# Modulation prologue: half the row tiles of the last two chunks move to column-tiled row matmuls on the tensor engine, with matching changes to the vector engine's share

A Trainium2 kernel in raw Bass, reviewed for correctness before it was run.

## The reference

~~~python
import jax, jax.numpy as jnp
from jax import lax
import numpy as np
D_MODEL = 2048
BATCH = 1
SEQ = 256
DEPTH = 1
ATTN_HEADS = 8
ATTN_HEAD_DIM = 128
ATTN_WIDTH = ATTN_HEADS * ATTN_HEAD_DIM
DILATED_PATTERNS = ((128, 1), (512, 4), (2048, 16))
Q_BLOCK = 128
ROPE_THETA = 500000.0
ROT_DIM = ATTN_HEAD_DIM // 4
HGRN_HEADS = 8
HGRN_EXPAND = 128
HGRN_HEAD_V = 128
HGRN_KEY_WIDTH = HGRN_HEADS * HGRN_EXPAND
HGRN_VAL_WIDTH = HGRN_HEADS * HGRN_HEAD_V
HGRN_CHUNK = 64
MIX_WIDTH = ATTN_WIDTH + HGRN_VAL_WIDTH
IN_WIDTH = 3 * ATTN_WIDTH + 2 * HGRN_KEY_WIDTH + 2 * HGRN_VAL_WIDTH
D_FF = 5632
CONV_WIDTH = 3
N_MOD = 6
EPS = 1e-6
kernel_name = "hybrid_dilated_swa_hgrn2_convffn_adaln"
def rms_norm(x, w):
    xf = x.astype(jnp.float32)
    y = xf * lax.rsqrt(jnp.mean(xf * xf, axis=-1, keepdims=True) + EPS)
    return y.astype(x.dtype) * w
def partial_rotary(x, positions):
    inv_freq = 1.0 / (ROPE_THETA ** (jnp.arange(0, ROT_DIM, 2, dtype=jnp.float32) / ROT_DIM))
    ang = positions.astype(jnp.float32)[..., None] * inv_freq
    cos = jnp.cos(ang)[:, :, None, :]
    sin = jnp.sin(ang)[:, :, None, :]
    xf = x[..., :ROT_DIM].astype(jnp.float32)
    x1, x2 = xf[..., : ROT_DIM // 2], xf[..., ROT_DIM // 2:]
    rot = jnp.concatenate([x1 * cos - x2 * sin, x2 * cos + x1 * sin], axis=-1).astype(x.dtype)
    return jnp.concatenate([rot, x[..., ROT_DIM:]], axis=-1)
def dilated_window_attention(q, k, v):
    B, S, H, Dh = q.shape
    nblk = S // Q_BLOCK
    scale = Dh ** -0.5
    qb = q.reshape(B, nblk, Q_BLOCK, H, Dh).transpose(1, 0, 2, 3, 4)
    def one_block(args):
        blk, q_blk = args
        t = blk * Q_BLOCK + jnp.arange(Q_BLOCK, dtype=jnp.int32)
        outs, lses = [], []
        for (w, d) in DILATED_PATTERNS:
            j = jnp.arange(w // d + 1, dtype=jnp.int32)
            idx = t[:, None] - d * j[None, :]
            valid = idx >= 0
            idxc = jnp.maximum(idx, 0)
            kg = jnp.take(k, idxc, axis=1)
            vg = jnp.take(v, idxc, axis=1)
            s = jnp.einsum('bqhd,bqjhd->bhqj', q_blk, kg).astype(jnp.float32) * scale
            s = jnp.where(valid[None, None], s, -jnp.inf)
            lse = jax.nn.logsumexp(s, axis=-1)
            p = jnp.exp(s - lse[..., None])
            outs.append(jnp.einsum('bhqj,bqjhd->bqhd', p.astype(v.dtype), vg).astype(jnp.float32))
            lses.append(lse)
        wmix = jax.nn.softmax(jnp.stack(lses, axis=0), axis=0)
        wmix = wmix.transpose(0, 1, 3, 2)[..., None]
        return jnp.sum(wmix * jnp.stack(outs, axis=0), axis=0).astype(q.dtype)
    o = lax.map(one_block, (jnp.arange(nblk, dtype=jnp.int32), qb))
    return o.transpose(1, 0, 2, 3, 4).reshape(B, S, H * Dh)
def hgrn2(q, f_logit, i, g, lb, gnorm_w):
    B, S, _ = q.shape
    H, K, V, C = HGRN_HEADS, HGRN_EXPAND, HGRN_HEAD_V, HGRN_CHUNK
    n = S // C
    f = lb + (1.0 - lb) * jax.nn.sigmoid(f_logit.astype(jnp.float32))
    log_f = jnp.log(f)
    kk = 1.0 - f
    qf = jax.nn.silu(q.astype(jnp.float32)) * (K ** -0.5)
    vf = i.astype(jnp.float32)
    def to_chunks(a, dim):
        return a.reshape(B, n, C, H, dim).transpose(1, 0, 3, 2, 4)
    qc, kc, lc, vc = to_chunks(qf, K), to_chunks(kk, K), to_chunks(log_f, K), to_chunks(vf, V)
    causal = jnp.tril(jnp.ones((C, C), dtype=bool))[:, :, None]
    def step(state, inp):
        q_c, k_c, l_c, v_c = inp
        b = jnp.cumsum(l_c, axis=2)
        decay = jnp.exp(jnp.where(causal, b[:, :, :, None, :] - b[:, :, None, :, :], -jnp.inf))
        a = jnp.einsum('bhtk,bhsk,bhtsk->bhts', q_c, k_c, decay)
        o = (jnp.einsum('bhtk,bhkv->bhtv', q_c * jnp.exp(b), state)
             + jnp.einsum('bhts,bhsv->bhtv', a, v_c))
        b_last = b[:, :, -1:, :]
        new_state = (jnp.exp(b_last[:, :, 0, :])[..., None] * state
                     + jnp.einsum('bhsk,bhsv->bhkv', k_c * jnp.exp(b_last - b), v_c))
        return new_state, o
    s0 = jnp.zeros((B, H, K, V), jnp.float32)
    _, o = lax.scan(step, s0, (qc, kc, lc, vc))
    o = o.transpose(1, 0, 3, 2, 4).reshape(B, S, H, V)
    o = o * lax.rsqrt(jnp.mean(o * o, axis=-1, keepdims=True) + EPS) * gnorm_w.astype(jnp.float32)
    o = o * jax.nn.silu(g.astype(jnp.float32)).reshape(B, S, H, V)
    return o.reshape(B, S, H * V).astype(q.dtype)
def causal_depthwise_conv(u, w, b):
    S = u.shape[1]
    kw = w.shape[0]
    up = jnp.pad(u, ((0, 0), (kw - 1, 0), (0, 0)))
    return sum(up[:, j:j + S] * w[j] for j in range(kw)) + b
def setup_inputs(seed: int = 0) -> dict:
    key = jax.random.key(seed)
    ks = jax.random.split(key, 16)
    f32 = jnp.float32
    nrm = lambda k, shape, s: jax.random.normal(k, shape, f32) * s
    x = jax.random.normal(ks[0], (BATCH, SEQ, D_MODEL), f32)
    c = jax.random.normal(ks[1], (BATCH, D_MODEL), f32)
    offset = jax.random.randint(ks[2], (BATCH, 1), 0, 1024, dtype=jnp.int32)
    positions = offset + jnp.arange(SEQ, dtype=jnp.int32)[None, :]
    return {
        "x": x,
        "c": c,
        "positions": positions,
        "w_ada": nrm(ks[3], (DEPTH, D_MODEL, N_MOD * D_MODEL), 0.5 * D_MODEL ** -0.5),
        "b_ada": nrm(ks[4], (DEPTH, N_MOD * D_MODEL), 0.01),
        "norm1_w": 1.0 + nrm(ks[5], (DEPTH, D_MODEL), 0.02),
        "w_in": nrm(ks[6], (DEPTH, D_MODEL, IN_WIDTH), D_MODEL ** -0.5),
        "lb_logits": nrm(ks[7], (DEPTH + 1, HGRN_KEY_WIDTH), 0.5),
        "gnorm_w": 1.0 + nrm(ks[8], (DEPTH, HGRN_HEAD_V), 0.02),
        "w_out": nrm(ks[9], (DEPTH, MIX_WIDTH, D_MODEL), MIX_WIDTH ** -0.5),
        "norm2_w": 1.0 + nrm(ks[10], (DEPTH, D_MODEL), 0.02),
        "w_up": nrm(ks[11], (DEPTH, D_MODEL, 2 * D_FF), D_MODEL ** -0.5),
        "conv_w": nrm(ks[12], (DEPTH, CONV_WIDTH, 2 * D_FF), CONV_WIDTH ** -0.5),
        "conv_b": nrm(ks[13], (DEPTH, 2 * D_FF), 0.01),
        "w_down": nrm(ks[14], (DEPTH, D_FF, D_MODEL), D_FF ** -0.5),
        "final_norm_w": 1.0 + nrm(ks[15], (D_MODEL,), 0.02),
    }
def reference(x, c, positions, w_ada, b_ada, norm1_w, w_in, lb_logits, gnorm_w, w_out,
              norm2_w, w_up, conv_w, conv_b, w_down, final_norm_w):
    B, S, _ = x.shape
    lb_all = jnp.cumsum(jax.nn.softmax(lb_logits.astype(jnp.float32), axis=0), axis=0)
    c_act = jax.nn.silu(c)
    for l in range(DEPTH):
        mod = c_act @ w_ada[l] + b_ada[l]
        sh1, sc1, g1, sh2, sc2, g2 = [m[:, None, :] for m in jnp.split(mod, N_MOD, axis=-1)]
        h = rms_norm(x, norm1_w[l]) * (1.0 + sc1) + sh1
        proj = h @ w_in[l]
        o0 = 0
        aq = proj[..., o0:o0 + ATTN_WIDTH]; o0 += ATTN_WIDTH
        ak = proj[..., o0:o0 + ATTN_WIDTH]; o0 += ATTN_WIDTH
        av = proj[..., o0:o0 + ATTN_WIDTH]; o0 += ATTN_WIDTH
        hq = proj[..., o0:o0 + HGRN_KEY_WIDTH]; o0 += HGRN_KEY_WIDTH
        hf = proj[..., o0:o0 + HGRN_KEY_WIDTH]; o0 += HGRN_KEY_WIDTH
        hi = proj[..., o0:o0 + HGRN_VAL_WIDTH]; o0 += HGRN_VAL_WIDTH
        hg = proj[..., o0:o0 + HGRN_VAL_WIDTH]
        qa = partial_rotary(aq.reshape(B, S, ATTN_HEADS, ATTN_HEAD_DIM), positions)
        ka = partial_rotary(ak.reshape(B, S, ATTN_HEADS, ATTN_HEAD_DIM), positions)
        va = av.reshape(B, S, ATTN_HEADS, ATTN_HEAD_DIM)
        y_attn = dilated_window_attention(qa, ka, va)
        y_rec = hgrn2(hq, hf, hi, hg, lb_all[l], gnorm_w[l])
        y_mix = jnp.concatenate([y_attn, y_rec], axis=-1) @ w_out[l]
        x = x + g1 * y_mix
        h = rms_norm(x, norm2_w[l]) * (1.0 + sc2) + sh2
        u = causal_depthwise_conv(h @ w_up[l], conv_w[l], conv_b[l])
        gate, up = u[..., :D_FF], u[..., D_FF:]
        x = x + g2 * ((jax.nn.silu(gate) * up) @ w_down[l])
    return rms_norm(x, final_norm_w)
_drawn_inputs = setup_inputs
def setup_inputs(seed=0):
    import zlib
    import numpy as np
    out = dict(_drawn_inputs(seed))
    spreads = {}
    factors = {'b_ada': 5.189,
     'norm1_w': 8.0,
     'lb_logits': 7.013,
     'gnorm_w': 8.0,
     'norm2_w': 8.0,
     'conv_b': 39.506,
     'final_norm_w': 7.547}
    for name, (base, spread) in spreads.items():
        noise = np.random.default_rng([zlib.crc32(name.encode()), seed]).standard_normal(out[name].shape)
        drawn = base * np.exp(spread * noise) if base else spread * noise
        out[name] = __import__('jax').numpy.asarray(drawn.astype(out[name].dtype))
    for name, factor in factors.items():
        out[name] = (out[name] * factor).astype(out[name].dtype)
    return out
~~~

## The kernel before

This version passed the check below.

Parts that the change does not touch are left out, as marked.

~~~python
from contextlib import ExitStack
import numpy as np
import concourse.bass as bass
from concourse import mybir
F32 = mybir.dt.float32
F32R = mybir.dt.float32r
U8 = mybir.dt.uint8
I32 = mybir.dt.int32
ALU = mybir.AluOpType
ACT = mybir.ActivationFunctionType
AX = mybir.AxisListType
P = 128
SEQ, D, FF = 256, 2048, 5632
KT = D // P
TB = SEQ // P
HEADS, DH = 8, 128
ROT = DH // 4
LEVELS = 8
MASKED = 6
NF = FF // P
EPS = 1e-6
SCALE = DH ** -0.5
UW = 512
UK = 2
RING = 4
AHEAD = RING
AW = D // 2
HQ, HF, HG, AQ, AK = 0, 8, 16, 24, 32
SH1, SC1, G1, SH2, SC2, G2 = range(6)
GROUPS = (("hq", 0), ("hf", 0), ("hi", 0), ("hq", 1), ("hf", 1), ("hi", 1), ("aq", 0), ("ak", 0), ("av", 0),
          ("aq", 1), ("ak", 1), ("av", 1), ("hg", 0), ("hg", 1))
COLUMN = {"aq": 0, "ak": 1024, "av": 2048, "hq": 3072, "hf": 4096, "hi": 5120, "hg": 6144}
SLOT = {"aq": AQ, "ak": AK, "hq": HQ, "hf": HF}
NG = len(GROUPS)
GROUP = {key: n for n, key in enumerate(GROUPS)}
PROJ_UNITS = NG * 8
EARLY = 3
CHUNK = (4, 4, 4, 2, 2)
CHUNKS, CT = len(CHUNK), max(CHUNK)
CH0 = [sum(CHUNK[:m]) for m in range(CHUNKS + 1)]
U0 = [EARLY * ch // UK for ch in CH0]
EARLY_UNITS = U0[-1]
LATER = U0[-2] + 2
BANK = [(2, 0, 4)[n] if n < EARLY else n % 2 * 2 for n in range(NG)]
def unit_of(u):
    if u < EARLY_UNITS:
        m = max(m for m in range(CHUNKS) if U0[m] <= u)
        pairs = CHUNK[m] // UK
        return (u - U0[m]) // pairs, CH0[m] // UK + (u - U0[m]) % pairs
    return u // 8, u % 8
EVAC_AT = [U0[-2] + CHUNK[-1] // UK * (n + 1) - 1 if n < EARLY else 8 * n + 7 for n in range(NG)]
PC_RING = 12
PE_TILES = ((2, 5, 8, 11), (2, 5, 8, 11), (2, 7, 12), (3, 7, 11), (3, 7, 11))
PE_AFTER = ((0, 1, 3, 4), (0, 1, 3), (0, 1, 3), (0, 1, 1))
SUM_AFTER = (4, 4, 4, 1)
LOADS_AT = ((3, 7, 11, 15, 15, 15), (3, 7, 11, 15, 15, 15), (3, 7, 11, 15, 15, 15), (5, 10, 15))
LOWS_AT = ((2, 4, 8, 11, 15, 15), (2, 4, 8, 11, 15, 15), (2, 4, 8, 11, 15, 15), (5, 10, 15))
PC_OF_PE = [c * KT + r for c in range(CHUNKS) for r in PE_TILES[c]]
PC_OF_DVE = [i for i in range(CHUNKS * KT) if i not in PC_OF_PE]
OUT0, UP0 = PROJ_UNITS, PROJ_UNITS + 32
HGRN_AT = [8 * (3 + hd) for hd in range(HEADS)]
ATT_AT = (71, 81, 90, 91, 98, 100, 106, 107)
ATT_S = (7, 7, 5, 7, 5, 7, 5, 7)
ATT_O = (7, 7, 4, 6, 4, 6, 4, 6)
ATT_BUF = (0, 0, 1, 0, 1, 0, 1, 0)
ROPE_OF = (("aq", 0), ("ak", 0), ("aq", 1), ("ak", 1))
ROPES = tuple(8 * GROUP[key] + 8 for key in ROPE_OF)
OUT_PAIRS = (0, 1, 2, 4, 5, 3, 6, 7)
HALVES = ((SH2, 0), (G1, 1), (G1, 0), (SH2, 1), (SC2, 0), (SC2, 1))
COLUMN_HALVES = (0, 3, 4, 5)
# ... lines 71 to 79 left out
PIECE_AT = piece_steps()
assert len(PIECE_AT) == 96
OUT_AT = (OUT0 + 8, OUT0 + 16, OUT0 + 24)
SUM_AT = (PIECE_AT[15] + 3, PIECE_AT[31] + 5, 95, 110, 127, 140)
SUM_BANK = (7, 7, 6, 6, 4, 7)
GATE_OF = (2, 3, 0, 1)
GATE_AT = (PIECE_AT[31] + 3, PIECE_AT[31] + 5, 95, 95)
GATE_BANK = (7, 7, 4, 6)
FINAL_DVE = ((0, slice(0, 768)), (0, slice(768, 1536)), (0, slice(1536, D)), (1, slice(0, 768)), (1, slice(1536, D)))
FINAL_ACT = ((1, slice(768, 1536)),)
# ... lines 90 to 104 left out
UP = Phase("channel", 22, 8, 0, (UP0, 8, UP0, len(PIECE_AT), 0))
DOWN = Phase("token", 4, 22, 0, UP.next(32))
ADA_PAIRS = 8
# ... lines 108 to 125 left out
def constants():
# ... lines 127 to 132 left out
    freq = np.tile(np.concatenate([-inv, inv]), P // ROT)[:, None]
# ... lines 134 to 141 left out
def build(nc, x, c, positions, w_ada, b_ada, norm1_w, w_in, lb_logits, gnorm_w, w_out,
# ... lines 143 to 146 left out
    x1_dram = nc.dram_tensor("x1_spill", (P, TB, D), F32, kind="Internal").ap()
    with ExitStack() as ctx:
        def at(off, name, shape, dt=F32):
            return nc.alloc_sbuf_tensor_at(name, [P] + shape, dt, offset=BASE + off)
        def sem(name):
            return ctx.enter_context(nc.semaphore(name))
        BASE = 16512
        K = 1024
        wraw = at(0, "wraw", [RING, UK, UW])
        araw = at(16 * K, "araw", [RING, AW])
        whi = at(32 * K, "whi", [RING, UK, UW], F32R)
        wlo = at(48 * K, "wlo", [RING, UK, UW], F32R)
        xT = at(16 * K, "xT", [KT, SEQ])
        h = at(64 * K, "h", [KT, 2, SEQ], F32R)
        xr = at(64 * K, "xr", [TB, D])
        g2b = at(80 * K, "g2b", [D])
        fnb = at(88 * K, "fnb", [D])
        Z = 96 * K
        pc = at(Z, "pc", [PC_RING, 2, CT * P])
        junk = at(Z + 48 * K, "junk", [D])
        x0 = at(Z + 56 * K, "x0", [TB, D])
        rows = at(Z + 73 * K + 512, "rows", [5, P])
        diag0 = at(Z + 88 * K + 512, "diag0", [TB, P])
        acc_c = at(Z + 94 * K, "acc_c", [2, 2, CT * P])
        htmp0 = at(Z + 48 * K, "htmp0", [4, SEQ])
        proj = at(Z, "proj", [40, SEQ])
        gtok = at(Z + 16 * K, "gtok", [TB, HEADS * DH])
        vtok = at(Z + 40 * K, "vtok", [TB, 2 * HEADS * DH])
        qk = at(Z + 56 * K, "qk", [LEVELS, TB, 2, P])
        k0 = at(Z + 82 * K, "k0", [P])
        amat = at(Z + 72 * K, "amat", [3 * P])
        smask = [at(Z + 73 * K + 512, "smask", [3 * P]), at(Z + 64 * K, "smask1", [3 * P])]
        prob = [at(Z + 75 * K, "prob", [3 * P]), at(Z + 65 * K + 512, "prob1", [3 * P])]
        probT = [at(Z + 76 * K + 512, "probT", [3 * P]), at(Z + 67 * K, "probT1", [3 * P])]
        tot = at(Z + 78 * K, "tot", [1024])
        lvm = at(Z + 102 * K, "lvm", [MASKED, TB, P], U8)
        tab = at(Z + 83 * K, "tab", [3 * P + 1])
        cosr = at(Z + 86 * K + 512, "cosr", [SEQ])
        sinr = at(Z + 87 * K + 512, "sinr", [SEQ])
        turn0 = at(Z + 88 * K + 512, "turn0", [SEQ])
# ... lines 187 to 195 left out
        x1 = at(Z + 40 * K, "x1", [TB, D])
        ytmp = at(Z + 69 * K, "ytmp", [UW])
        htmp = at(Z + 64 * K, "htmp", [2, SEQ])
        diag = at(Z + 66 * K, "diag", [TB, P])
# ... lines 200 to 211 left out
        Q = Z + 104 * K
# ... lines 213 to 216 left out
        NPRM = 65 + 4 * 88
# ... lines 218 to 241 left out
        acol = small[:, 240:244]
        bank = ctx.enter_context(nc.psum_tensor("bank", [P, 8, 512], F32))
        ps = [bank[:, b, :] for b in range(8)]
        col2 = [ps[SUM_BANK[hh]][:, 400 + 8 * hh:408 + 8 * hh] for hh in range(6)]
        s_in = sem("s_in")
        s_tab = sem("s_tab")
        s_c = sem("s_c")
        s_inc = sem("s_inc")
        s_cst = sem("s_cst")
        s_lvm = sem("s_lvm")
        s_x = [sem("s_xa"), sem("s_xb")]
        s_xre = sem("s_xre")
        s_w = [sem(f"s_w{j}") for j in range(RING)]
        s_pc = [sem(f"s_pc{j}") for j in range(PC_RING)]
        s_pcp = sem("s_pcp")
        s_pcd = sem("s_pcd")
        s_diag0 = sem("s_diag0")
        s_gate = sem("s_gate")
        s_a = [sem(f"s_a{j}") for j in range(RING)]
        s_hi = sem("s_hi")
        s_lo = sem("s_lo")
        s_ada = sem("s_ada")
        s_pe = sem("s_pe")
        s_ev = sem("s_ev")
        s_evt = sem("s_evt")
        s_evac = sem("s_evac")
        s_acch = [sem("s_acch0"), sem("s_acch1")]
        s_accg = sem("s_accg")
        s_red = sem("s_red")
        s_g2h = sem("s_g2h")
        s_g2l = sem("s_g2l")
        s_redc = sem("s_redc")
        s_col = sem("s_col")
        s_colr = sem("s_colr")
# ... lines 276 to 383 left out
        def _(sp):
            def load_first(i):
                if i >= PC_RING:
                    if i - PC_RING in PC_OF_PE:
                        sp.wait_ge(s_pcp, PC_OF_PE.index(i - PC_RING) + 1)
                    else:
                        sp.wait_ge(s_pcd, PC_OF_DVE.index(i - PC_RING) + 1)
                m, row = i // KT, i % KT * P
                src = w_ada[row:row + P, 0:2 * D].rearrange("p (m n) -> p m n", m=2)[:, :, CH0[m] * P:CH0[m + 1] * P]
                sp.dma_start(pc[:, i % PC_RING, :, 0:CHUNK[m] * P], src).then_inc(s_pc[i % PC_RING], 16)
            def load(v, src):
                if v >= RING:
# ... lines 396 to 446 left out
            def pairs(first, last, ada):
                with sp.Fori(first, last) as i:
                    for half in range(2):
                        for j in range(8):
                            load_unit(w_up, i * 16 + (ph.unit0 + half * 8 + j), j % RING, j * UK * P, i * UW + half * FF)
                            if ada and j % 4 == 1:
                                n = half * 2 + j // 4
                                load_ada(i * 4 + (ph.ada0 + n), n, G2, i * (2 * P) + n // 2 * P, n % 2)
            pairs(0, ADA_PAIRS, True)
            pairs(ADA_PAIRS, ph.groups // 2, False)
            ph = DOWN
            with sp.Fori(0, ph.groups // 2) as i:
                for half in range(2):
                    for j in range(ph.units):
                        n = half * ph.units + j
                        load_unit(w_down, i * (2 * ph.units) + (ph.unit0 + n), n % RING, j * UK * P, i * (2 * UW) + half * UW)
            for n, (b, cols) in enumerate(FINAL_DVE):
                sp.wait_ge(s_fin, n + 1)
                sp.dma_start(out_tok[:, b, cols], xr[:, b, cols]).then_inc(s_out, 16)
            sp.wait_ge(s_out, 6 * 16)
        @block.gpsimd
        def _(gp):
            st = Steps(gp, s_p)
            gp.memset(ones[:], 1.0).then_inc(s_cst, 1)
            gp.memset(epsc, EPS).then_inc(s_cst, 1)
            def init_acc(a, mod, done):
                st.then(gp.memset(a, 0.0))
                gp.dma_start(a[0:1, :], b_ada[:, mod * D:(mod + 1) * D]).then_inc(done, 16)
            def init_half(hh):
                mod, half = HALVES[hh]
                a = acc[:, half * AW:(half + 1) * AW]
                st.then(gp.memset(a, 0.0))
                gp.dma_start(a[0:1, :], b_ada[:, mod * D + half * AW:mod * D + (half + 1) * AW]).then_inc(s_acch[half], 16)
            gp.dma_start(tab[:], tab_f32[:, P:]).then_inc(s_tab, 16)
            gp.dma_start(rtmp[:, 0, :].bitcast(I32), positions.to_broadcast([P, SEQ])).then_inc(s_tab, 16)
            gp.memset(epsq, EPS * DH).then_inc(s_cst, 1)
            gp.memset(amat[:], 0.0).then_inc(s_cst, 1)
            gp.memset(tot[:], 1.0).then_inc(s_cst, 1)
            def gather(r):
                name, g = ROPE_OF[r]
# ... lines 487 to 500 left out
            for s in range(UP0):
                if s == LATER - RING:
                    gp.wait_ge(s_redc, CHUNKS)
                    init_half(0)
                    init_half(1)
# ... lines 506 to 534 left out
        def _(act):
            st = Steps(act, s_s)
            r0 = 16
            for src in (norm1_w.rearrange("o (r p) -> (o r) p", p=P),
                        norm2_w.rearrange("o (r p) -> (o r) p", p=P), lb_logits.rearrange("o (r p) -> (o r) p", p=P),
                        gnorm_w, b_ada[:, 0:2 * D].rearrange("o (r p) -> (o r) p", p=P)):
                n = src.shape[0]
                act.dma_start(rows[r0:r0 + n, 0, :], src).then_inc(s_inc, 16)
                r0 += n
            def hi_part(slot, count, ready=None):
                act.wait_ge(s_w[slot], count)
                if ready is not None:
                    act.wait_ge(s_pe, ready)
                act.activation(whi[:, slot], wraw[:, slot], ACT.Copy).then_inc(s_hi, 1)
            def hi_ahead(ph, unit0, i, j, pe0, loads):
                hi_part((unit0 + j) % RING, i * loads + ((unit0 + j) // RING + 1) * 16, slot_free(ph, pe0, j))
            act.wait_ge(s_prmT, 1)
            act.activation(csilu, ps[0][:, 0:16], ACT.Silu).then_inc(s_csilu, 1)
            act.wait_ge(s_cst, 5)
            for b in range(TB):
                act.wait_ge(s_x[b], 16)
                if b:
                    st.wait()
                st.do(act.activation(junk[:], x0[:, b, :], ACT.Square, accum_out=ss[:, b:b + 1]))
            st.wait()
            act.activation(rstd, ss, ACT.Sqrt, bias=epsc, scale=1.0 / D).then_inc(s_rt, 1)
            for k in range(KT // 2):
                act.wait_ge(s_xT, k + 1)
                act.activation(xT[:, 2 * k:2 * k + 2, :], ps[2 + k % 4][:, :].rearrange("p (a t) -> p a t", a=2),
                               ACT.Copy).then_inc(s_xTc, 1)
            def first_hi(v):
                hi_part(v % RING, (v // RING + 1) * 16, v - RING + 1 if v >= RING else None)
            def chunk_hi(n):
                act.wait_ge(s_redc, n + 1)
                for k in range(CH0[n], CH0[n + 1]):
                    if k >= 4:
                        act.wait_ge(s_h, k - 3)
                    act.activation(htmp0[:, k % 4], xT[:, k, :], ACT.Identity, bias=B1[:, k:k + 1], scale=A1[:, k:k + 1]).then_inc(s_ht, 1)
                    act.activation(h[:, k, 0, :], xT[:, k, :], ACT.Identity, bias=B1[:, k:k + 1], scale=A1[:, k:k + 1]).then_inc(s_hhi, 1)
            for v in range(LATER):
                first_hi(v)
                for n in range(CHUNKS):
                    if v == U0[n] + 1:
                        chunk_hi(n)
                if v == U0[2] + 1:
                    act.wait_ge(s_lbd, 1)
                    act.activation(lbe, lbe, ACT.Exp).then_inc(s_lbe, 1)
            def evacuate(n):
                name, g = GROUPS[n]
                act.wait_ge(s_pe, EVAC_AT[n] + 1)
                for q in range(2):
                    src = ps[BANK[n] + q]
                    if name in ("hi", "av"):
                        col = (name == "av") * HEADS * DH + g * UW
                        act.activation(vtok[:, q, col:col + UW], src, ACT.Copy).then_inc(s_ev, 1)
                    elif name == "hg":
                        act.activation(gtok[:, q, g * UW:(g + 1) * UW], src, ACT.Silu).then_inc(s_ev, 1)
                    else:
                        first = SLOT[name] + 4 * g + 2 * q
                        func = {"hq": ACT.Silu, "hf": ACT.Sigmoid, "aq": ACT.Copy, "ak": ACT.Copy}[name]
                        act.activation(proj[:, first:first + 2, :], src.rearrange("p (a t) -> p a t", a=2), func).then_inc(s_ev, 1)
            def normalise(a):
                buf = ATT_BUF[a]
                act.wait_ge(s_rden, a + 1)
                act.activation(prob[buf][:, 0:P], prob[buf][:, 0:P], ACT.Copy, scale=rden[buf][:, 0:1]).then_inc(s_pn, 1)
                act.activation(prob[buf][:, P:], prob[buf][:, P:], ACT.Copy, scale=rden[buf][:, 1:2]).then_inc(s_pn, 1)
            def x1_squares(g, b):
                act.wait_ge(s_x1, 2 * g + b + 1)
                if g or b:
                    act.wait_ge(s_x1sq, 2 * g + b)
                act.activation(x1sq[:], x1[:, b, g * UW:(g + 1) * UW], ACT.Square, accum_out=ssg[:, b, g:g + 1]).then_inc(s_x1sq, 1)
            def x1_columns(g):
                for q in range(2):
                    act.wait_ge(s_x1T, 2 * g + q + 1)
                    act.activation(x1T[:, 4 * g + 2 * q:4 * g + 2 * q + 2, :],
                                   ps[4 + 2 * (g % 2) + q].rearrange("p (a t) -> p a t", a=2), ACT.Copy).then_inc(s_x1Tc, 1)
            def last_level(hd):
                w, old, new = P // 2, qk[:, LEVELS - 2, :, 1], qk[:, LEVELS - 1, :, 1]
                act.wait_ge(s_half, hd + 1)
                act.activation(new[:, :, w:], old[:, :, w:], ACT.Copy).then_inc(s_last, 1)
                for b in range(TB):
                    act.activation(new[:, b, 0:w], old[:, b, 0:w], ACT.Copy,
                                   scale=factors_by_block(LEVELS - 2)[:, b, 2:3]).then_inc(s_last, 1)
            def merge_keys(hd, levels):
                for l in levels:
# ... lines 620 to 623 left out
                    if l:
                        act.activation(second_halves(k_of(l, 0), l), second_halves(k_of(l, 1), l), ACT.Copy).then_inc(s_km, 1)
                    else:
                        act.activation(k0[:].rearrange("p (n c w) -> p n c w", c=2, w=1), of_both(0, k_of(0, 0), k_of(0, 1)),
                                       ACT.Copy).then_inc(s_km, 1)
            for s in range(LATER - AHEAD, UP0):
                v = s + AHEAD
# ... lines 631 to 642 left out
                for hd in range(HEADS):
# ... lines 644 to 653 left out
                    if s == s0:
# ... lines 655 to 657 left out
                        act.activation(qk[:, 0].rearrange("p b a (n c) -> p (b a) n c", c=2)[:, 1:3], decays(0), ACT.Identity,
                                       bias=ones[:, 0:1], scale=-1.0).then_inc(s_ks, 1)
                    elif s == s0 + 2:
                        merge_keys(hd, range(2))
                    elif s == s0 + 4:
                        merge_keys(hd, range(2, LEVELS - 1))
                    elif s == s0 + 9:
                        act.wait_ge(s_mB, hd + 1)
                        act.wait_ge(s_cross, hd + 1)
                        for b in range(TB):
                            for first, w, i in ((0, 32, 6), (64, 32, 6), (0, 64, 7)):
                                r0, c0 = first + b * w, first + (1 - b) * w
                                act.activation(amat[r0:r0 + w, b * P + c0:b * P + c0 + w], level_out(i)[r0:r0 + w, c0:c0 + w],
                                               ACT.Copy).then_inc(s_mC, 1)
                        act.activation(amat[:, 2 * P:], ps[6][:, 3 * P:], ACT.Copy).then_inc(s_crossC, 1)
                    elif s == s0 + 11:
                        act.wait_ge(s_o, hd + 1)
# ... lines 675 to 678 left out
                        act.wait_ge(s_scA, hd + 1)
                        act.activation(proj[:, HQ + hd, :], ps[6][:, 0:SEQ], ACT.Copy).then_inc(s_oc, 1)
                if s == HGRN_AT[HEADS - 1] + 17:
                    st.wait()
                    act.activation(ord_, oss, ACT.Sqrt, bias=epsq, scale=1.0 / DH).then_inc(s_ort, 1)
                for a in range(HEADS):
# ... lines 685 to 694 left out
                    elif s == s0 + 6:
                        act.wait_ge(s_pT, a + 1)
                        if before:
                            act.wait_ge(s_ao, before[-1] + 1)
                        act.activation(probT[buf][:], ps[ATT_S[a]][:, 0:3 * P], ACT.Copy).then_inc(s_pTc, 1)
                    elif s == s0 + 8:
                        act.wait_ge(s_ao, a + 1)
                        act.activation(mhi_a[:, a, :], ps[ATT_O[a]][:, 0:SEQ], ACT.Copy).then_inc(s_amh, 1)
                for e in range(4):
                    if s == GATE_AT[e] + 1:
                        act.wait_ge(s_gate, e + 1)
                        act.activation(g1q[GATE_OF[e]], ps[GATE_BANK[e]], ACT.Copy).then_inc(s_g1, 1)
                for half, at_, banks in ((0, 107, (0, 1)), (1, 115, (5, 7))):
                    if s == at_:
# ... lines 709 to 735 left out
            def ffn_half(i, half, finished, first=0):
                pe0 = (i * 2 + half) * ph.pe_per + ph.pe0
                banks = bank[:, 4 - 4 * half:8 - 4 * half, 256:512]
                for j in range(AHEAD + first, 8 + AHEAD):
                    hi_ahead(ph, ph.unit0 + half * 8, i, j, pe0, 64)
                    if j == AHEAD and finished:
                        if half:
                            act.wait_ge(s_convu, i + 1)
                        else:
                            act.wait_ge(s_convg, i)
                        act.activation(evt[:], banks, ACT.Copy).then_inc(s_evt, 1)
                    if j == AHEAD + 5:
                        if half:
                            act.wait_ge(s_convg, i + 1)
                            act.activation(gate[:], gate[:], ACT.Silu).then_inc(s_silu, 1)
                        elif finished:
                            act.wait_ge(s_prod, i)
                            act.activation(act_hi[:, bass.ds(i * 4 - 4, 4), :], up[:], ACT.Copy).then_inc(s_acthi, 1)
            ffn_half(0, 0, False, 4)
            ffn_half(0, 1, True)
# ... lines 756 to 758 left out
            def final_squares(g):
                if g == 0:
                    act.wait_ge(s_red, CHUNKS + 1)
                for b in range(TB):
                    final_square(g, b)
            def final_square(g, b):
                act.wait_ge(s_xg, 2 * g + b + 1)
                if g or b:
                    act.wait_ge(s_xsq, 2 * g + b)
                act.activation(xsq[:], xr[:, b, g * UW:(g + 1) * UW], ACT.Square, accum_out=ssf[:, b, g:g + 1]).then_inc(s_xsq, 1)
            ph = DOWN
            for g in range(ph.groups):
                for j in range(AHEAD, ph.units + AHEAD):
                    if g == 0 and j == AHEAD:
                        act.wait_ge(s_convg, 11)
                        act.activation(evt[:], bank[:, 4:8, 256:512], ACT.Copy).then_inc(s_evt, 1)
                    unit = ph.unit0 + g * ph.units + j
                    if unit < ph.unit0 + ph.groups * ph.units:
                        hi_part(unit % RING, (unit // RING + 1) * 16, slot_free(ph, ph.pe0 + g * ph.pe_per, j))
                    if g == 0 and j == AHEAD + 2:
                        act.wait_ge(s_ada, DOWN.ada0 + 4)
                        act.activation(onesr[:], ones[:], ACT.Copy).then_inc(s_g2h, 1)
                        act.activation(g2hi[:], acc_g2[:], ACT.Copy).then_inc(s_g2h, 1)
                    if g == 0 and j == AHEAD + 5:
                        act.wait_ge(s_prod, 11)
                        act.activation(act_hi[:, NF - 4:, :], up[:], ACT.Copy).then_inc(s_acthi, 1)
                    if g and j == AHEAD + 2:
                        final_squares(g - 1)
# ... lines 787 to 792 left out
            act.wait_ge(s_rs, 2)
            for n, (b, cols) in enumerate(FINAL_ACT):
                act.activation(xr[:, b, cols], xr[:, b, cols], ACT.Copy, scale=ss[:, b:b + 1]).then_inc(s_fina, 1)
                act.wait_ge(s_fina, n + 1)
                act.dma_start(out_tok[:, b, cols], xr[:, b, cols]).then_inc(s_out, 16)
        @block.tensor
        def _(pe):
            pe.wait_ge(s_c, 2 * 16)
            pe.transpose(ps[0][:, 0:16], rows[0:16, 0, :], ident[0:16, 0:16]).then_inc(s_prmT, 1)
            pe.wait_ge(s_inc, 5 * 16)
            pe.transpose(ps[1][:, 0:97], rows[0:97, 0, :], ident[0:97, 0:97]).then_inc(s_prmT, 1)
            def first_piece(i):
                c, r = i // KT, i % KT
                pe.wait_ge(s_pc[i % PC_RING], (i // PC_RING + 1) * 16)
                if r == PE_TILES[c][0]:
                    if c >= 2:
                        pe.wait_ge(s_redc, c - 1)
                for k in range(2 * CHUNK[c]):
                    part, tile = k // CHUNK[c], k % CHUNK[c]
                    last = pe.matmul(ps[6 + c % 2][:, k:k + 1], pc[:, i % PC_RING, part, tile * P:(tile + 1) * P],
                                     csilu[:, r:r + 1], start=(r == PE_TILES[c][0] and k == 0), stop=False,
                                     skip_group_check=True)
                last.then_inc(s_pcp, 1)
            def chunk_columns(c):
                pe.wait_ge(s_pcd, sum(i < (c + 1) * KT for i in PC_OF_DVE))
                for k in range(2 * CHUNK[c]):
                    part, tile = k // CHUNK[c], k % CHUNK[c]
                    last = pe.matmul(ps[6 + c % 2][:, k:k + 1], acc_c[:, c % 2, part, tile * P:(tile + 1) * P], ones[:, 0:1],
                                     start=False, stop=True, skip_group_check=True)
                last.then_inc(s_red, 1)
            pe.wait_ge(s_csilu, 1)
            first_piece(2)
            for k in range(KT // 2):
                if k >= 4:
                    pe.wait_ge(s_xTc, k - 3)
                for a in range(2):
                    for b in range(TB):
                        if k == 0 and a == 0:
                            pe.wait_ge(s_diag0, b + 1)
                        last = pe.matmul(ps[2 + k % 4][:, a * SEQ + b * P:a * SEQ + (b + 1) * P],
                                         x0[:, b, (2 * k + a) * P:(2 * k + a + 1) * P], diag0[:, b], start=True, stop=True)
                last.then_inc(s_xT, 1)
            first_piece(5)
            first_piece(8)
            first_piece(11)
            chunk_columns(0)
            pe.wait_ge(s_xTc, KT // 2)
# ... lines 840 to 887 left out
            def hgrn_out(hd):
# ... lines 889 to 894 left out
                pe.matmul(ps[6][:, P:SEQ], amat[:, 2 * P:], vtok[:, 0, cols], start=True, stop=False)
                pe.matmul(ps[6][:, P:SEQ], amat[:, P:2 * P], vtok[:, 1, cols], start=False, stop=True).then_inc(s_o, 1)
            def hgrn_transposes(half, banks):
                pe.wait_ge(s_y, 8 * half + 8)
# ... lines 899 to 927 left out
            def attn_out(a):
# ... lines 929 to 939 left out
                pe.matmul(out[:, P:SEQ], vtok[:, 1, cols], pT[:, SEQ:], start=False, stop=True,
                          skip_group_check=True).then_inc(s_ao, 1)
            def column_sums(hh):
                pe.wait_ge(s_ada, 16 * (hh + 1) + 4)
# ... lines 944 to 953 left out
            def gate_rows(e):
# ... lines 955 to 964 left out
                col = GATE_OF[e] * UW
                pe.matmul(ps[GATE_BANK[e]], ones[:], acc[:, col:col + UW], start=True, stop=True).then_inc(s_gate, 1)
            def keep_busy(n):
                for _ in range(n):
# ... lines 969 to 1021 left out
                    pe.wait_ge(s_pTc, HEADS)
                    hgrn_transposes(1, (5, 7))
            for u in range(PROJ_UNITS):
                n, j = unit_of(u)
                if j == 0 and n >= EARLY:
                    pe.wait_ge(s_ev, ev(n - EARLY if n < 5 else n - 2))
                pe.wait_ge(s_lo, u + 1)
                if n < EARLY:
                    pe.wait_ge(s_h, UK * (j + 1))
                if GROUPS[n][0] in ("hi", "av", "hg"):
                    token_unit(BANK[n], j, u % RING, lambda kk, tok: h[:, kk, 0, tok], lambda kk, tok: h[:, kk, 1, tok], j * UK)
                else:
                    channel_unit(n, j, u % RING)
                if u < U0[-2]:
                    m = max(m for m in range(CHUNKS) if U0[m] <= u)
                    for r, at_ in zip(PE_TILES[m + 1], PE_AFTER[m]):
                        if u - U0[m] == at_:
                            first_piece((m + 1) * KT + r)
                    if u - U0[m] == SUM_AFTER[m]:
                        chunk_columns(m + 1)
                after(u)
            def mix_hi(kk, tok):
                return (mhi_a if kk < HEADS else mhi_h)[:, kk % HEADS, tok]
            def mix_lo(kk, tok):
                return (mlo_a if kk < HEADS else mlo_h)[:, kk % HEADS, tok]
            for g in range(4):
                for j in range(8):
                    u = OUT0 + 8 * g + j
                    if j == 0:
                        if g == 0:
                            pe.wait_ge(s_hmix, 2)
                        elif g == 1:
                            pe.wait_ge(s_ev, ev(NG - 1))
# ... lines 1055 to 1121 left out
            def second_gate():
                pe.wait_ge(s_g2l, 1)
                pe.wait_ge(s_evac, DOWN.tile0 + 4)
                for q in range(4):
                    cols = slice(q * UW, (q + 1) * UW)
                    pe.matmul(ps[4 + q], onesr[:], g2hi[:, cols], start=True, stop=False)
                    last = pe.matmul(ps[4 + q], onesr[:], g2lo[:, cols], start=False, stop=True)
                last.then_inc(s_red, 1)
            def down_group(ph, i, hi, lo, unit0, bank0, reuse, ready, tail=False):
                for j in range(ph.units - (RING if tail else 0)):
                    slot = (unit0 + j) % RING
# ... lines 1133 to 1150 left out
            for g in range(ph.groups):
                if g == 2:
                    pe.wait_ge(s_redc, CHUNKS + 1)
                down_group(ph, g, lambda k, b: act_hi[:, k, b * P:(b + 1) * P], lambda k, b: act_lo[:, k, b * P:(b + 1) * P],
                           ph.unit0 + g * ph.units, 2 * g, 6,
# ... lines 1156 to 1167 left out
        def _(dve):
# ... lines 1169 to 1189 left out
            def angles():
                posf, ang, turns, wrap = rtmp[:, 0, :], sinr[:], cosr[:], rtmp[:, 1, :]
                MAGIC = 1.5 * 2 ** 23
# ... lines 1193 to 1202 left out
                    st.then(dve.scalar_tensor_tensor(out=ang, in0=turns, scalar=-part, in1=ang, op0=ALU.mult, op1=ALU.add))
                PI = float(np.float32(3.1415925))
                st.then(dve.tensor_scalar(ang, ang, PI, -PI, ALU.min, ALU.max))
                st.then(dve.tensor_scalar(turns, ang, np.pi / 2, None, ALU.add))
                st.then(dve.tensor_scalar(wrap, turns, PI, -2 * np.pi, ALU.is_gt, ALU.mult))
                st.then(dve.tensor_tensor(turns, turns, wrap, ALU.add))
                dve.tensor_scalar(turns, turns, PI, -PI, ALU.min, ALU.max).then_inc(s_ang, 1)
            def lo_part(unit, slot, ready):
                dve.wait_ge(s_hi, unit)
                dve.wait_ge(s_pe, ready)
                dve.tensor_tensor(wlo[:, slot], wraw[:, slot], whi[:, slot].bitcast(F32), ALU.subtract).then_inc(s_lo, 1)
            def first_piece(i):
                c, r = i // KT, i % KT
                dve.wait_ge(s_pc[i % PC_RING], (i // PC_RING + 1) * 16)
                a, new = acc_c[:, c % 2, :, 0:CHUNK[c] * P], pc[:, i % PC_RING, :, 0:CHUNK[c] * P]
                if r == 0:
                    if c >= 2:
                        dve.wait_ge(s_red, c - 1)
                    ins = dve.tensor_scalar(a, new, csilu[:, r:r + 1], None, ALU.mult)
                else:
                    dve.wait_ge(s_pcd, PC_OF_DVE.index(i))
                    ins = dve.scalar_tensor_tensor(out=a, in0=new, scalar=csilu[:, r:r + 1], in1=a, op0=ALU.mult, op1=ALU.add)
                ins.then_inc(s_pcd, 1)
            def chunk(c):
                n, cols, sums = CHUNK[c], slice(CH0[c], CH0[c + 1]), ps[6 + c % 2]
                dve.wait_ge(s_red, c + 1)
                st.do(dve.tensor_tensor(B1[:, cols], sums[:, 0:n], b_shift[:, cols], ALU.add))
                st.then(dve.tensor_tensor(acol[:, 0:n], sums[:, n:2 * n], b_scale[:, cols], ALU.add))
                dve.tensor_tensor(A1[:, cols], acol[:, 0:n], n1w[:, cols], ALU.mult).then_inc(s_redc, 1)
                for k in range(CH0[c], CH0[c + 1]):
                    dve.wait_ge(s_ht, k + 1)
                    dve.wait_ge(s_hhi, k + 1)
                    dve.tensor_tensor(h[:, k, 1, :], htmp0[:, k % 4], h[:, k, 0, :].bitcast(F32), ALU.subtract).then_inc(s_h, 1)
                    e = k - CH0[c]
                    if c + 1 < CHUNKS and e % 2:
                        first_piece((c + 1) * KT + e // 2)
            def first_lo(v):
                dve.wait_ge(s_hi, v + 1)
                dve.tensor_tensor(wlo[:, v], wraw[:, v], whi[:, v].bitcast(F32), ALU.subtract).then_inc(s_lo, 1)
            dve.wait_ge(s_csilu, 1)
            for r in range(KT):
                if r not in PE_TILES[0]:
                    first_piece(r)
                if r == 1:
                    parameters()
                elif r == 3:
                    dve.wait_ge(s_rt, 1)
                    st.then(dve.reciprocal(ss, rstd))
                    for b in range(TB):
                        dve.tensor_scalar(diag0[:, b], ident[:, ::-1] if b else ident[:], ss[:, b:b + 1], None, ALU.mult).then_inc(s_diag0, 1)
# ... lines 1253 to 1258 left out
            chunk(0)
            for c in range(CHUNKS - 1):
                v = U0[c] + 2
                for r in range(KT):
                    if r not in PE_TILES[c + 1] and r >= CHUNK[c] // 2:
                        first_piece((c + 1) * KT + r)
                    for _ in range(LOWS_AT[c].count(r)):
# ... lines 1266 to 1526 left out
            PER = 22
# ... lines 1528 to 1553 left out
            for g in range(ph_down.groups):
                pe0 = ph_down.pe0 + g * ph_down.pe_per
                for j in range(AHEAD, ph_down.units + AHEAD):
# ... lines 1557 to 1566 left out
                    if g == 0 and AHEAD + 13 <= j < AHEAD + 17:
                        q = j - AHEAD - 13
                        dve.wait_ge(s_red, CHUNKS + 1)
                        ins = dve.tensor_copy(g2b[:, q * UW:(q + 1) * UW], ps[4 + q])
                        if q < 3:
                            st.do(ins)
                        else:
                            ins.then_inc(s_redc, 1)
                    if g and j == AHEAD + 4:
                        for b in range(TB):
# ... lines 1577 to 1579 left out
                if g == 0:
                    dve.wait_ge(s_xr, 32)
                    dve.wait_ge(s_redc, CHUNKS + 1)
                for b in range(TB):
                    cols = slice(g * UW, (g + 1) * UW)
# ... lines 1585 to 1595 left out
_INS = ["x", "c", "positions", "w_ada", "b_ada", "norm1_w", "w_in", "lb_logits", "gnorm_w", "w_out",
        "norm2_w", "w_up", "conv_w", "conv_b", "w_down", "final_norm_w"]
def kernel(**inputs):
# ... lines 1599 to 1605 left out
    for name, a in [(n, _np.ascontiguousarray(inputs[n])) for n in _INS] + [("tab_f32", f32), ("tab_lv", lv)]:
        arrays[f"in_{name}"] = a
        args.append(nc.dram_tensor(f"in_{name}", a.shape, _mybir.dt.from_np(a.dtype), kind="ExternalInput").ap())
    args.append(nc.dram_tensor("out_0", (1, SEQ, D), _mybir.dt.float32, kind="ExternalOutput").ap())
# ... lines 1610 to 1613 left out
~~~

## The change

For chunks 3 and 4 of the shift/scale modulation, the tensor engine takes the first eight row tiles instead of three. It uses a 32-wide stationary `csil32` (one real column, 31 zeros) and streams 512 weight columns per matmul into four PSUM quadrants side by side. The scalar engine copies the bank to `rowsum`, and a matmul against `ones` folds the four partial rows into columns. The vector engine keeps the last eight tiles of each of these chunks in `acc_c`, which shortens its work before the projections.

~~~diff
--- before.py
+++ after.py
@@ -49,10 +49,12 @@
         return (u - U0[m]) // pairs, CH0[m] // UK + (u - U0[m]) % pairs
     return u // 8, u % 8
 EVAC_AT = [U0[-2] + CHUNK[-1] // UK * (n + 1) - 1 if n < EARLY else 8 * n + 7 for n in range(NG)]
 PC_RING = 12
-PE_TILES = ((2, 5, 8, 11), (2, 5, 8, 11), (2, 7, 12), (3, 7, 11), (3, 7, 11))
-PE_AFTER = ((0, 1, 3, 4), (0, 1, 3), (0, 1, 3), (0, 1, 1))
+PE_TILES = ((2, 5, 8, 11), (2, 5, 8, 11), (2, 7, 12), tuple(range(8)), tuple(range(8)))
+BY_ROWS = 3
+PE_AFTER = ((0, 1, 3, 4), (0, 1, 3))
+ROWS_AFTER = {2: (0, 1), 3: (0, 1)}
 SUM_AFTER = (4, 4, 4, 1)
 LOADS_AT = ((3, 7, 11, 15, 15, 15), (3, 7, 11, 15, 15, 15), (3, 7, 11, 15, 15, 15), (5, 10, 15))
 LOWS_AT = ((2, 4, 8, 11, 15, 15), (2, 4, 8, 11, 15, 15), (2, 4, 8, 11, 15, 15), (5, 10, 15))
 PC_OF_PE = [c * KT + r for c in range(CHUNKS) for r in PE_TILES[c]]
@@ -167,8 +169,10 @@
         x0 = at(Z + 56 * K, "x0", [TB, D])
         rows = at(Z + 73 * K + 512, "rows", [5, P])
         diag0 = at(Z + 88 * K + 512, "diag0", [TB, P])
         acc_c = at(Z + 94 * K, "acc_c", [2, 2, CT * P])
+        csil32 = at(Z + 102 * K, "csil32", [KT, 32])
+        rowsum = at(Z + 76 * K, "rowsum", [UW])
         htmp0 = at(Z + 48 * K, "htmp0", [4, SEQ])
         proj = at(Z, "proj", [40, SEQ])
         gtok = at(Z + 16 * K, "gtok", [TB, HEADS * DH])
         vtok = at(Z + 40 * K, "vtok", [TB, 2 * HEADS * DH])
@@ -253,8 +257,10 @@
         s_xre = sem("s_xre")
         s_w = [sem(f"s_w{j}") for j in range(RING)]
         s_pc = [sem(f"s_pc{j}") for j in range(PC_RING)]
         s_pcp = sem("s_pcp")
+        s_rows = sem("s_rows")
+        s_csil32 = sem("s_csil32")
         s_pcd = sem("s_pcd")
         s_diag0 = sem("s_diag0")
         s_gate = sem("s_gate")
         s_a = [sem(f"s_a{j}") for j in range(RING)]
@@ -467,8 +473,9 @@
         @block.gpsimd
         def _(gp):
             st = Steps(gp, s_p)
             gp.memset(ones[:], 1.0).then_inc(s_cst, 1)
+            gp.memset(csil32[:], 0.0).then_inc(s_csil32, 1)
             gp.memset(epsc, EPS).then_inc(s_cst, 1)
             def init_acc(a, mod, done):
                 st.then(gp.memset(a, 0.0))
                 gp.dma_start(a[0:1, :], b_ada[:, mod * D:(mod + 1) * D]).then_inc(done, 16)
@@ -549,8 +556,10 @@
             def hi_ahead(ph, unit0, i, j, pe0, loads):
                 hi_part((unit0 + j) % RING, i * loads + ((unit0 + j) // RING + 1) * 16, slot_free(ph, pe0, j))
             act.wait_ge(s_prmT, 1)
             act.activation(csilu, ps[0][:, 0:16], ACT.Silu).then_inc(s_csilu, 1)
+            act.wait_ge(s_csil32, 1)
+            act.activation(csil32[:, :, 0], ps[0][:, 0:16], ACT.Silu).then_inc(s_csil32, 1)
             act.wait_ge(s_cst, 5)
             for b in range(TB):
                 act.wait_ge(s_x[b], 16)
                 if b:
@@ -561,8 +570,13 @@
             for k in range(KT // 2):
                 act.wait_ge(s_xT, k + 1)
                 act.activation(xT[:, 2 * k:2 * k + 2, :], ps[2 + k % 4][:, :].rearrange("p (a t) -> p a t", a=2),
                                ACT.Copy).then_inc(s_xTc, 1)
+            def chunk_rows(c):
+                act.wait_ge(s_pcp, sum(i < (c + 1) * KT for i in PC_OF_PE))
+                if c > BY_ROWS:
+                    act.wait_ge(s_red, c)
+                act.activation(rowsum[:], ps[6 + c % 2], ACT.Copy).then_inc(s_rows, 1)
             def first_hi(v):
                 hi_part(v % RING, (v // RING + 1) * 16, v - RING + 1 if v >= RING else None)
             def chunk_hi(n):
                 act.wait_ge(s_redc, n + 1)
@@ -574,8 +588,10 @@
             for v in range(LATER):
                 first_hi(v)
                 for n in range(CHUNKS):
                     if v == U0[n] + 1:
+                        if n >= BY_ROWS:
+                            chunk_rows(n)
                         chunk_hi(n)
                 if v == U0[2] + 1:
                     act.wait_ge(s_lbd, 1)
                     act.activation(lbe, lbe, ACT.Exp).then_inc(s_lbe, 1)
@@ -812,9 +828,23 @@
                     last = pe.matmul(ps[6 + c % 2][:, k:k + 1], pc[:, i % PC_RING, part, tile * P:(tile + 1) * P],
                                      csilu[:, r:r + 1], start=(r == PE_TILES[c][0] and k == 0), stop=False,
                                      skip_group_check=True)
                 last.then_inc(s_pcp, 1)
+            def first_rows(c, batch):
+                if batch == 0:
+                    pe.wait_ge(s_csil32, 2)
+                    pe.wait_ge(s_redc, c - 1)
+                for r in range(4 * batch, 4 * batch + 4):
+                    i, q = c * KT + r, r % 4 * 32
+                    pe.wait_ge(s_pc[i % PC_RING], (i // PC_RING + 1) * 16)
+                    pe.matmul(ps[6 + c % 2][q:q + 32, :], csil32[:, r, :], pc[:, i % PC_RING, :, 0:CHUNK[c] * P],
+                              start=(batch == 0), stop=(batch == 1), skip_group_check=True, tile_position=(0, q)).then_inc(s_pcp, 1)
             def chunk_columns(c):
+                if c >= BY_ROWS:
+                    pe.wait_ge(s_rows, c - BY_ROWS + 1)
+                    for k in range(2 * CHUNK[c]):
+                        pe.matmul(ps[6 + c % 2][:, k:k + 1], rowsum[:, k * P:(k + 1) * P], ones[:, 0:1], start=(k == 0), stop=False,
+                                  skip_group_check=True)
                 pe.wait_ge(s_pcd, sum(i < (c + 1) * KT for i in PC_OF_DVE))
                 for k in range(2 * CHUNK[c]):
                     part, tile = k // CHUNK[c], k % CHUNK[c]
                     last = pe.matmul(ps[6 + c % 2][:, k:k + 1], acc_c[:, c % 2, part, tile * P:(tile + 1) * P], ones[:, 0:1],
@@ -1033,11 +1063,16 @@
                 else:
                     channel_unit(n, j, u % RING)
                 if u < U0[-2]:
                     m = max(m for m in range(CHUNKS) if U0[m] <= u)
-                    for r, at_ in zip(PE_TILES[m + 1], PE_AFTER[m]):
-                        if u - U0[m] == at_:
-                            first_piece((m + 1) * KT + r)
+                    if m + 1 < BY_ROWS:
+                        for r, at_ in zip(PE_TILES[m + 1], PE_AFTER[m]):
+                            if u - U0[m] == at_:
+                                first_piece((m + 1) * KT + r)
+                    else:
+                        for batch, at_ in enumerate(ROWS_AFTER[m]):
+                            if u - U0[m] == at_:
+                                first_rows(m + 1, batch)
                     if u - U0[m] == SUM_AFTER[m]:
                         chunk_columns(m + 1)
                 after(u)
             def mix_hi(kk, tok):
@@ -1214,9 +1249,9 @@
             def first_piece(i):
                 c, r = i // KT, i % KT
                 dve.wait_ge(s_pc[i % PC_RING], (i // PC_RING + 1) * 16)
                 a, new = acc_c[:, c % 2, :, 0:CHUNK[c] * P], pc[:, i % PC_RING, :, 0:CHUNK[c] * P]
-                if r == 0:
+                if i - 1 not in PC_OF_DVE and (r == 0 or c >= BY_ROWS):
                     if c >= 2:
                         dve.wait_ge(s_red, c - 1)
                     ins = dve.tensor_scalar(a, new, csilu[:, r:r + 1], None, ALU.mult)
                 else:
@@ -1233,9 +1268,9 @@
                     dve.wait_ge(s_ht, k + 1)
                     dve.wait_ge(s_hhi, k + 1)
                     dve.tensor_tensor(h[:, k, 1, :], htmp0[:, k % 4], h[:, k, 0, :].bitcast(F32), ALU.subtract).then_inc(s_h, 1)
                     e = k - CH0[c]
-                    if c + 1 < CHUNKS and e % 2:
+                    if c + 1 < BY_ROWS and e % 2:
                         first_piece((c + 1) * KT + e // 2)
             def first_lo(v):
                 dve.wait_ge(s_hi, v + 1)
                 dve.tensor_tensor(wlo[:, v], wraw[:, v], whi[:, v].bitcast(F32), ALU.subtract).then_inc(s_lo, 1)
~~~

## The check

The check is the build for the chip, then a run in the instruction-level simulator with its race detector on. The run must end, and the outputs must be finite and agree with the reference within bounds. The ways it can end:

A. it passes
B. a data race: two accesses to the same memory (SBUF, PSUM or DRAM) that nothing orders, a PSUM bank conflict among them
C. a semaphore race: a wait that different increments can meet, or an increment or clear that is not ordered with a wait and can change what the wait sees
D. deadlock or hang: instructions wait on each other for ever, whether the build finds the cycle, the simulator stops, or the run times out
E. NaN or inf turns up in an output or on the way
F. wrong values: finite, but they differ from the reference by more than the check allows
G. a read of memory that was never written or still holds another tile's data, or an access out of bounds
H. the build refuses the kernel: no space, an operand or instruction that the hardware rules do not allow, or a check of the builder such as low-precision accumulation
I. the chip stops the program with an error

## The review, before the run

Constants used: `CH0` = 0,4,8,12,14,16; `U0` = 0,6,12,18,21,24; `LATER` = 23. PE pieces per chunk are 4,4,3,8,8, and the other 53 of 80 belong to DVE.

**Least trusted: the first DVE piece of a chunk.** The new test is `if i - 1 not in PC_OF_DVE and (r == 0 or c >= BY_ROWS):`. The neighbour test applies to every chunk, not only those at or after `BY_ROWS`.
- i=0: -1 is not in the list, so `tensor_scalar` initialises `acc_c[:, 0]`. Correct.
- i=16 (c=1, r=0): i-1=15 is tile 15 of chunk 0. `PE_TILES[0]` is (2,5,8,11), so 15 is in `PC_OF_DVE` and the test is false. The else branch waits `s_pcd` >= 12, which is met, and runs `scalar_tensor_tensor(... in1=a ...)` on `acc_c[:, 1]`.
- No visible instruction writes that half, Z+98K to Z+102K, before this one. The shown startup memsets and buffers lie elsewhere. The later initialisation of `acc` comes only after `s_redc` reaches `CHUNKS`.
- i=32 (c=2): 31 is also a DVE piece, so chunk 2 adds onto chunk 0's finished sum in `acc_c[:, 0]`. That would be finite but wrong.
- i=56 and i=72: 55 and 71 are PE pieces, so both initialise. 57 and 73 onward accumulate. Only chunk 0 and the new chunks are correct.

Never-written SBUF is NaN in the simulator, so `acc_c[:, 1]` stays NaN through chunk 1. `chunk_columns(1)` carries it into `sums`, then `A1`/`B1` for k=4..7, then `h`, every projection and the output.

**PSUM banks 6 and 7.** `first_rows` waits `s_redc` >= c-1, so chunk c-2 has been read out of the bank. The four `start=True` matmuls of batch 0 write different quadrants. The Trainium skill's PSUM page makes the zero region one bank by the quadrants written, so they do not clear each other, and batch 1 accumulates. The 31 zero columns fill the rest of each quadrant, so ACT's full-bank read is defined. `chunk_columns` waits `s_rows` before its `start=(k == 0)`, then overwrites cleared columns. Safe.

**`rowsum`.** ACT writes it after `s_pcp` reaches 19 or 27, matching 4+4+3+8 and +8. The second write waits `s_red` >= 4, so chunk 3's reads are over. Z+76K begins where `rows` ends, and `prob`/`probT` are attention buffers used much later. Safe.

**`csil32`.** Memset gives 1, ACT waits for 1 and makes 2, PE waits for 2. Its second read of `ps[0]` precedes ACT's `s_hi` increments, on which PE's later bank-0 units depend through `s_lo`. It shares Z+102K with `lvm`, whose load is not shown. An early load would race, but the separate `s_lvm` suggests a later one. This stays open.

**Deadlock.**
- PE waits for `s_rows` 1 after u=16. ACT supplies it at v=19, whose `first_hi` needs only `s_pe` >= 16.
- PE waits for `s_rows` 2 after u=19. ACT supplies it at v=22, needing `s_pe` >= 19.
- Loads 60..63 need pieces 48..51, which PE consumes after u=12. Loads 76..79 need 64..67, consumed after u=18. Neither closes a cycle.
- DVE's loop covers r=8..15 for both new chunks, and `chunk` no longer issues r=0 there.

**Shapes.** The moving operand is [128,2,256], 512 columns for [32,512], exactly one bank. Output partitions 0/32/64/96 agree with `tile_position=(0, q)`. A builder objection to fp32 column tiling is possible but unsupported by the pages.

The underlying fault is an uninitialised read. Because the simulator marks such memory with NaN, NaN is the likely report rather than a refused read.

A 2%, B 8%, C 1%, D 2%, E 60%, F 6%, G 16%, H 4%, I 1%.

Forecast: E

## The result

The version read memory that it had not written, or went out of bounds.

~~~text
RuntimeError: Attempt to read data for sbuf tensor acc_c_63 (id: 20) accessed memory that's uninitialized
~~~

## The repair

A later version passed the same check. Against the failing version:

~~~diff
--- before.py
+++ after.py
@@ -1244,19 +1244,19 @@
                 dve.tensor_scalar(turns, turns, PI, -PI, ALU.min, ALU.max).then_inc(s_ang, 1)
             def lo_part(unit, slot, ready):
                 dve.wait_ge(s_hi, unit)
                 dve.wait_ge(s_pe, ready)
                 dve.tensor_tensor(wlo[:, slot], wraw[:, slot], whi[:, slot].bitcast(F32), ALU.subtract).then_inc(s_lo, 1)
             def first_piece(i):
                 c, r = i // KT, i % KT
                 dve.wait_ge(s_pc[i % PC_RING], (i // PC_RING + 1) * 16)
                 a, new = acc_c[:, c % 2, :, 0:CHUNK[c] * P], pc[:, i % PC_RING, :, 0:CHUNK[c] * P]
-                if i - 1 not in PC_OF_DVE and (r == 0 or c >= BY_ROWS):
+                if r == (len(PE_TILES[c]) if c >= BY_ROWS else 0):
                     if c >= 2:
                         dve.wait_ge(s_red, c - 1)
                     ins = dve.tensor_scalar(a, new, csilu[:, r:r + 1], None, ALU.mult)
                 else:
                     dve.wait_ge(s_pcd, PC_OF_DVE.index(i))
                     ins = dve.scalar_tensor_tensor(out=a, in0=new, scalar=csilu[:, r:r + 1], in1=a, op0=ALU.mult, op1=ALU.add)
                 ins.then_inc(s_pcd, 1)
             def chunk(c):
                 n, cols, sums = CHUNK[c], slice(CH0[c], CH0[c + 1]), ps[6 + c % 2]
~~~

## Why

**The fault.** In the vector engine's `first_piece`, the test that chooses between starting and continuing a sum became:

`if i - 1 not in PC_OF_DVE and (r == 0 or c >= BY_ROWS):`

When it is true, `tensor_scalar` writes `acc_c[:, c % 2]` without reading it. When it is false, `scalar_tensor_tensor` reads the same half through `in1=a`. The old test, `if r == 0:`, started a sum at row tile 0 of every chunk.

The new test also requires that the previous piece, `i - 1`, is not a vector-engine piece. `i` is numbered across chunks, so at row tile 0 of any chunk after the first, the previous piece is the last tile of the previous chunk.

- i=0: -1 is not in the list, so the sum starts. This initialises `acc_c[:, 0]`.
- i=16, chunk 1, r=0: i-1 is 15, tile 15 of chunk 0. `PE_TILES[0]` is (2, 5, 8, 11), so 15 is in `PC_OF_DVE`, the test is false, and the piece accumulates.
- i=32, chunk 2, r=0: 31 is tile 15 of chunk 1, also a vector-engine piece. This one accumulates too.
- i=56 and i=72, r=8 of chunks 3 and 4: 55 and 71 belong to the tensor engine, so these two start correctly.

**How the message comes about.** The loop over `range(KT)` runs the pieces of chunk 0 and uses only `acc_c[:, 0]`. Then `chunk(0)` runs. At k=1, where e=1, it calls `first_piece((c + 1) * KT + e // 2)`, which is piece 16.

Its else branch waits for `s_pcd` to reach `PC_OF_DVE.index(16)`, which is 12. Chunk 0 supplies exactly 12, so the wait passes. The instruction then reads `acc_c[:, 1]`, whose only writers in the shown code are the vector engine's pieces, and this is the first of them. The simulator refuses: "Attempt to read data for sbuf tensor acc_c_63 (id: 20) accessed memory that's uninitialized".

The message names the tensor, not the half or the instruction. The tensor engine's read of this half in `chunk_columns(1)` comes later, because it waits for 24 vector-engine pieces. That leaves piece 16 as the first reader.

Piece 32 was not reached. By the code it would have added chunk 2 onto chunk 0's finished sum. Its skipped `dve.wait_ge(s_red, c - 1)` matters less, since `chunk(0)` already waits on `s_red` earlier in the same engine's program.

**The repair.** It changes only this line:

`if r == (len(PE_TILES[c]) if c >= BY_ROWS else 0):`

For chunks 0 to 2 the first vector-engine tile is 0. For chunks 3 and 4 it is `len(PE_TILES[c])`, which is 8, because the tensor engine takes `tuple(range(8))`. Every chunk now starts with `tensor_scalar`, so pieces 16 and 32 overwrite their half.

This is a cure. The correct initial value is produced, the stale sum in chunk 2 goes too, and the outputs agreed with the reference. The formula depends on the tensor engine's tiles being a prefix of the chunk.

Nothing else differs between the two versions. The column-tiled matmuls, `csil32`, `rowsum`, the `s_rows` and `s_csil32` counts and the revised schedule stand unchanged in the passing version, so they did not cause the stop. That pass includes the race detector, so it reported no race on the bytes `csil32` shares with `lvm`. The left-out lines that load `lvm` still do not show what orders the two.

## On a chip

Yes, by the code (not run): chunk 1 would add its products to whatever bytes `acc_c[:, 1]` held, and chunk 2 would add to chunk 0's finished sum whatever the memory held, giving wrong shifts and scales for chunk 2's columns, and for chunk 1's unless those bytes happened to be zero. Nothing in the code would raise an error. What SBUF holds at the start is not stated by any page, so the size of chunk 1's error is unknown.

## The review in hindsight

The review found the exact cause but chose letter E, giving G 16%. The deciding step was the per-chunk evaluation: "i-1=15 is tile 15 of chunk 0. `PE_TILES[0]` is (2,5,8,11), so 15 is in `PC_OF_DVE` and the test is false." It also checked the `s_pcd` wait against 12, predicted the stale sum in chunk 2, and cleared pieces 56 and 72.

The step that went wrong came at the end: "Because the simulator marks such memory with NaN, NaN is the likely report rather than a refused read." That assumed a read of unwritten memory passes silently and shows only later as NaN. The review had itself labelled the fault "an uninitialised read". That read, at piece 16, precedes everything in the chain it traced through `sums`, `A1`/`B1` and `h`. With the question being how the check fails first, the earliest event in that chain was the better choice; the simulator stopped there.

## What to carry to other kernels

When a change alters which pieces of a reduction an engine owns, list the first piece it owns in every group and evaluate the start-or-accumulate test for each, including groups the change was not meant to touch. A test on the preceding index of a numbering that runs across groups can look into the previous group. In the run above, a read of SBUF that nothing had written stopped the simulator at the read, before any NaN could reach an output.
